# A change to a kernel

A Trainium2 kernel in Tile. Each change is traced through the code before it is run; then its result is given, and at the end why.

## The inputs

From the reference program:

~~~python
D_MODEL = 1024
BATCH = 1
SEQ = 512
DEPTH = 1
GRID_W = 64
CTX_LEN = 256
N_Q_HEADS = 8
N_KV_HEADS = 2
HEAD_DIM = 64
GROUP = N_Q_HEADS // N_KV_HEADS
ATTN_DIM = N_Q_HEADS * HEAD_DIM
KV_DIM = N_KV_HEADS * HEAD_DIM
CONV_DIM = D_MODEL - ATTN_DIM
MIX_DIM = ATTN_DIM + CONV_DIM
CONV_K = 3
OFF_K = ATTN_DIM
OFF_V = OFF_K + KV_DIM
OFF_B = OFF_V + KV_DIM
OFF_C = OFF_B + CONV_DIM
OFF_U = OFF_C + CONV_DIM
MIX_IN_DIM = OFF_U + CONV_DIM
D_FF = 2816
N_MOD = 9
ROPE_THETA = 10000.0
Q_BLOCK = 128
ATTN_SCALE = HEAD_DIM ** -0.5
EPS = 1e-6
D_MIX = D_MODEL
RET_HEADS = 4
RET_WIDTH = D_MIX // 2
RET_DK = RET_WIDTH // RET_HEADS
RET_DV = RET_WIDTH // RET_HEADS
GLA_HEADS = 4
GLA_WIDTH = D_MIX - RET_WIDTH
GLA_DV = GLA_WIDTH // GLA_HEADS
GLA_DK = GLA_DV // 2
GLA_RANK = 16
GLA_GATE_NORM = 16.0
CHUNK = 64
ROPE_BASE = 10000.0
N_KEYS = 128
N_EXPERTS = N_KEYS * N_KEYS
PEER_HEADS = 8
PEER_TOPK = 16
PEER_DQ = 256
PEER_BLOCK = 128
N_MOD_2 = 6
IN_COLS = sum(IN_SIZES)
def setup_inputs(seed=0):
    out = dict(first_inputs(seed))
    for name, value in second_inputs(seed + 1).items():
        if name != "x":
            out[name + "_2"] = value
    return out
def setup_inputs(seed=0):
    import zlib
    import numpy as np
    out = dict(_drawn_inputs(seed))
    spreads = {}
    factors = {'norm_ffn1': 4.836,
     'q_norm': 8.0,
     'k_norm': 8.0,
     'attn_out_norm': 3.888,
     'conv_out_norm': 3.896,
     'norm_ffn2': 5.283,
     'norm1_w_2': 5.11,
     'norm2_w_2': 4.561,
     'gla_gk_bias_f_2': 7.121,
     'gla_gk_bias_b_2': 7.716,
     'norm_f_w_2': 2.837}
    for name, (base, spread) in spreads.items():
        noise = np.random.default_rng([zlib.crc32(name.encode()), seed]).standard_normal(out[name].shape)
        drawn = base * np.exp(spread * noise) if base else spread * noise
        out[name] = __import__('jax').numpy.asarray(drawn.astype(out[name].dtype))
    for name, factor in factors.items():
        out[name] = (out[name] * factor).astype(out[name].dtype)
    return out
~~~

## The kernel

This version passes the check below. Parts that the changes do not touch are left out, as marked.

~~~python
from contextlib import ExitStack
import numpy as np
import concourse.bass as bass
import concourse.tile as tile
from concourse import mybir
F32 = mybir.dt.float32
F16 = mybir.dt.float16
U32 = mybir.dt.uint32
I32 = mybir.dt.int32
AF = mybir.ActivationFunctionType
ALU = mybir.AluOpType
AX = mybir.AxisListType.X
MUL, ADD, SUB = ALU.mult, ALU.add, ALU.subtract
P = 128
D = 1024
KT = 8
T = 512
NT = 4
TC = 256
DFF = 2816
NJ = 22
EPS = 1e-6
NEG = -3.0e38
WS = 64.0
AS = 0.125
# ... lines 26 to 32 stand in the diff
    i = np.arange(P)[None, :]
    f = np.float32
    c["ident"] = (i == j).astype(f)
    c["iota"] = np.broadcast_to(i, (P, P)).astype(f)
    c["le"] = (j <= i).astype(f)
    c["lemid"] = (j <= i).astype(f) - (j <= 63).astype(f)
    c["ge"] = (j >= i).astype(f)
    c["gemid"] = (j >= i).astype(f) - (j >= 64).astype(f)
    c["gt"] = (j > i).astype(f)
    c["lt"] = (j < i).astype(f)
    c["relf"] = np.maximum(i - j, 0).astype(f)
    c["relb"] = np.maximum(j - i, 0).astype(f)
    c["qdf"] = np.broadcast_to(i + 1, (P, P)).astype(f)
    c["qdb"] = np.broadcast_to(P - i, (P, P)).astype(f)
    c["kcol"] = np.concatenate([127 - j, j, 255 - j, 127 - j, j, 128 + j, 0 * j + 128, 0 * j], 1).astype(f)
    t = np.arange(T)
    row, col = (t // 64).astype(f), (t % 64).astype(f)
    def rope(nf):
        inv = (f(10000.0) ** (-np.arange(nf, dtype=f) / f(nf))).astype(f)
        ang = np.concatenate([row[:, None] * inv, col[:, None] * inv], 1).astype(f)
        return [a.reshape(NT, P, 2 * nf).transpose(1, 0, 2).reshape(P, -1).astype(f) for a in (np.cos(ang), np.sin(ang))]
    c["cos1"], c["sin1"] = rope(16)
    c["cos2"], c["sin2"] = rope(32)
    off, arrs, o = {}, [], 0
    for k, v in c.items():
        off[k] = (o, v.shape[1])
        o += v.shape[1]
        arrs.append(v)
# ... lines 61 to 75 left out
class Buf:
    def __init__(self, ap, off, n):
        self.ap, self.off, self.n = ap, off, n
    def f(self, *shape, at=0):
        n = int(np.prod(shape))
        assert at + n <= self.n
        return shp(self.ap[:, at:at + n], shape)
    def h(self, *shape, at=0):
        n = int(np.prod(shape))
        assert at % 2 == 0 and n % 2 == 0 and at + n <= 2 * self.n
        return shp(self.ap[:, at // 2:(at + n) // 2].bitcast(F16), shape)
    def u(self, *shape, at=0):
        n = int(np.prod(shape))
        return shp(self.ap[:, at:at + n].bitcast(U32), shape)
NARENA = 51900
def build(tc, A, cst, coff, out, stop=None, dbg=None):
# ... lines 92 to 95 left out
    psp = es.enter_context(tc.tile_pool(name="psp", bufs=1, space=bass.MemoryType.PSUM))
    drp = es.enter_context(tc.tile_pool(name="drp", bufs=1, space=bass.MemoryType.DRAM))
    es.enter_context(tc.manual_schedule())
    es.enter_context(nc.allow_non_contiguous_dma(reason="strided weight tiles"))
    V, S, G, PE, SP = nc.vector, nc.scalar, nc.gpsimd, nc.tensor, nc.sync
    arena = sb.tile([P, NARENA], F32, name="arena")
    holes = [(0, NARENA)]
    def al(n, top=False):
        n = -(-n // 8) * 8
        for i in (range(len(holes) - 1, -1, -1) if top else range(len(holes))):
            o, m = holes[i]
            if m >= n:
                if top:
                    holes[i] = (o, m - n)
                    b = Buf(arena[:, o + m - n:o + m], o + m - n, n)
                else:
                    holes[i] = (o + n, m - n)
                    b = Buf(arena[:, o:o + n], o, n)
                if holes[i][1] == 0:
                    holes.pop(i)
                return b
        raise MemoryError(f"arena: {n} wanted, {holes}")
    def fr(*bs):
        for b in bs:
            holes.append((b.off, b.n))
        holes.sort()
        i = 0
        while i + 1 < len(holes):
            if holes[i][0] + holes[i][1] == holes[i + 1][0]:
                holes[i] = (holes[i][0], holes[i][1] + holes[i + 1][1])
                holes.pop(i + 1)
            else:
                i += 1
    def room(n):
        return any(m >= n for _, m in holes)
    banks = [psp.tile([P, 512], F32, name=f"bank{i}") for i in range(8)]
    def checkpoint(name, ap):
        if dbg is not None and name in dbg:
# ... lines 134 to 137 left out
            G.dma_start(o, ap)
        if stop == name:
            raise Stop
    def mm(o, l, r, start=True, stop=True):
        PE.matmul(o, l, r, start=start, stop=stop)
    def tr(o, i):
        PE.transpose(o, i, (ident if i.dtype == F32 else ident16)[:i.shape[0], :i.shape[0]])
    def mm3(o, ws, xs, first=True, last=True):
        n = len(ws)
        for k in range(n):
            (wh, wl), (xh, xl) = ws[k], xs[k]
            mm(o, wh, xh, first and k == 0, False)
            mm(o, wh, xl, False, False)
            mm(o, wl, xh, False, last and k == n - 1)
    def act(o, i, f=AF.Copy, **kw):
        S.activation(o, i, f, **kw)
    flip = [0]
    def copy(o, i):
        flip[0] ^= 1
        if flip[0]:
            act(o, i)
        else:
            V.tensor_copy(o, i)
    def stt(o, a, s, b, op0, op1):
        V.scalar_tensor_tensor(o, a, s, b, op0=op0, op1=op1)
    def tt(o, a, b, op, e=None):
        (e or V).tensor_tensor(o, a, b, op=op)
    def tsc(o, a, s, op, s2=None, op2=None, e=None):
        if op2 is None:
            (e or V).tensor_scalar(o, a, s, None, op0=op)
        else:
            (e or V).tensor_scalar(o, a, s, s2, op0=op, op1=op2)
    W4 = {k: v[0] for k, v in A.items() if len(v.shape) == 4}
    W = {k: (v[0] if len(v.shape) == 3 and v.shape[0] == 1 else v) for k, v in A.items()}
    def cdma(o, key, eng=None):
        a, n = coff[key]
        (eng or S).dma_start(o, cst[:, a:a + n])
    NSTG, NSPL = 2, 5
    stg_free = [al(2048) for _ in range(NSTG)]
    raw_free = []
    spl_free = [al(2048) for _ in range(NSPL)]
    q_load, q_raw, q_split = [], [], []
    staged, ready = {}, {}
    def pump_load():
        while q_load and stg_free:
            key, fn = q_load.pop(0)
            staged[key] = stg_free.pop(0)
            fn(staged[key])
            q_split.append(key)
    def pump_raw():
        while q_raw and raw_free:
            key, fn = q_raw.pop(0)
            staged[key] = raw_free.pop(0)
            fn(staged[key])
    info = {}
    def pump_split(n=99):
        pump_load()
        while q_split and spl_free and n > 0:
            key = q_split.pop(0)
            b, s = staged.pop(key), spl_free.pop(0)
            m, sc_ = info[key]
            hi, lo = s.h(m), s.h(m, at=s.n)
            for c in range(0, m, 1024):
                e = min(c + 1024, m)
                act(hi[:, c:e], b.f(m)[:, c:e], scale=sc_)
                stt(lo[:, c:e], b.f(m)[:, c:e], sc_, hi[:, c:e], MUL, SUB)
            ready[key] = s
            stg_free.append(b)
            pump_load()
            n -= 1
    def need(key):
        while key not in ready:
            before = len(ready)
            pump_split(1)
# ... lines 212 to 216 left out
    def done_raw(key):
        raw_free.append(staged.pop(key))
        pump_raw()
    def done(key):
        spl_free.append(ready.pop(key))
    def ring(lst, n, size=2048):
        while len(lst) > n:
            fr(lst.pop())
        while len(lst) < n:
            lst.append(al(size))
    def wload(key, w, r0, nk, c0, ncol, scale=WS):
        src = w[r0:r0 + nk * P, c0:c0 + ncol].rearrange("(k p) c -> p k c", p=P)
        info[key] = (nk * ncol, scale)
        q_load.append((key, lambda b: SP.dma_start(b.f(nk, ncol), src)))
    def rload(key, eng):
        kind, c, h = key
        src = W["w_ada" if kind == "ada" else "w_mod_2"][512 * h:512 * h + 512, 512 * c:512 * c + 512]
        q_raw.append((key, lambda b: eng.dma_start(b.f(4, 512), src.rearrange("(k p) c -> p k c", p=P))))
    def wk(b, nk, ncol, c0, n=P):
        h, l = b.h(nk, ncol), b.h(nk, ncol, at=2048)
        return [(h[:, k, c0:c0 + n], l[:, k, c0:c0 + n]) for k in range(nk)]
    small = lambda n: al(n).f(n)
    ident, ones, iota = small(P), small(P), small(P)
    ident16 = al(64).h(P)
    vec, mods, mods2, sc, eps, mcol = small(256), small(144), small(96), small(32), small(8)[:, 0:1], small(64)
    rst = al(768).f(768)
    tmpb = [al(512) for _ in range(3)]
    tmps = [b.f(512) for b in tmpb]
    tmp = Rot(tmps)
    m3 = mods.rearrange("p (n j) -> p n j", j=2)
    m23 = mods2.rearrange("p (n j) -> p n j", j=2)
# ... lines 248 to 252 left out
    def vrow(t, name, ap, n):
        S.dma_start(rows[t][r[t]:r[t] + n, :], ap)
# ... lines 255 to 258 left out
    cdma(ident, "ident")
# ... lines 260 to 268 left out
    xtok, ctok = b_xt.f(NT, D), b_ct.f(2, D)
    for hh in range(2):
        SP.dma_start(xtok[:, 2 * hh:2 * hh + 2], A["x"][0, 256 * hh:256 * hh + 256].rearrange("(a p) d -> p a d", p=P))
    for ch in range(11):
        for g in range(2):
            wload(("f1", ch, g), W["w_ffn1_in"], 0, KT, DFF * g + 256 * ch, 256)
    for n in range(8):
        for hh in range(2):
            wload(("f1o", n, hh), W["w_ffn1_out"], 11 * P * hh, 11, P * n, P)
    ring(raw_free, 8)
    for c in (2, 0, 1, 3):
        if c == 3:
            pump_load()
            SP.dma_start(ctok, A["ctx"][0].rearrange("(a p) d -> p a d", p=P))
        for h in range(2):
            rload(("ada", c, h), SP)
# ... lines 285 to 295 left out
    V.tensor_copy(ident16, ident)
# ... lines 297 to 303 left out
    XA, XB, XC = slice(0, 256), slice(256, 512), slice(512, 768)
# ... lines 305 to 314 left out
        act(r_, b, AF.Sqrt, bias=eps, scale=1.0 / n)
# ... lines 316 to 338 left out
        for _ in modnorm_g(*args):
# ... lines 340 to 342 left out
    def step(g, n=1):
        for _ in range(n):
            if next(g, 1):
                return
    def drain(g):
        for _ in g:
# ... lines 349 to 356 left out
        return b.h(KT, n), b.h(KT, n, at=KT * n)
    hk = lambda h, cs=slice(None): [(h[0][:, k, cs], h[1][:, k, cs]) for k in range(h[0].shape[1])]
    b_x, b_c = al(4096), al(2048)
    xT, cT = b_x.f(KT, T), b_c.f(KT, TC)
# ... lines 361 to 442 left out
    b_h, b_hc = al(4096), al(2048)
    hx, hc = hpair(b_h, T), hpair(b_hc, TC)
# ... lines 445 to 461 left out
    def ffn(tag, ctx, hook, mid=None):
# ... lines 463 to 466 left out
        for ch in range(11):
            bs = [sets(), sets()]
            ws = [[wk(need((tag, ch, g)), KT, 256, P * jj) for g in range(2)] for jj in range(2)]
# ... lines 470 to 498 left out
    def ffn_out(tag, acts, ctx, gx, gc, hook, post, more=None, stat=None):
# ... lines 500 to 505 left out
        def evac(n, cs, b):
            x_, g = (cT[:, n], gc) if cs is XC else (xT[:, n, cs], gx)
# ... lines 508 to 526 left out
        ws = [wk(need((tag, n, hh)), 11, P, 0) for hh in range(2)]
# ... lines 528 to 554 left out
    for ch in (2, 3, 4, 5, 0, 1, 6, 7, "lr", 9, 8, 10, 11, 12, 13):
        c0, nc_ = (3584, 32) if ch == "lr" else (256 * ch, 256)
# ... lines 557 to 586 left out
    IW = 1.0 / WS
# ... lines 588 to 599 left out
    cdma(b_rp.f(128, at=128), "sin1", SP)
# ... lines 601 to 604 left out
    gbk = Rot(banks[4:6])
# ... lines 606 to 636 left out
        V.tensor_reduce(ss, t, axis=AX, op=ADD)
# ... lines 638 to 655 left out
        hnorm(b_kc.f(4, 64), 4, b_sm.f(4, at=48))
# ... lines 657 to 662 left out
        hnorm(x, 10, b_sm.f(10, at=12 * a))
# ... lines 664 to 731 left out
    def scores(a, h):
        g = h // 4
        q = qT[:, h, P * a:P * a + P]
        n, s_ = nm(), spair()
# ... lines 736 to 760 left out
        for st in range(6):
# ... lines 762 to 768 left out
    def attn_norm(a):
        at = b_at[a].f(512)
        st = ss4[:, a:a + 1]
        act(b_p[a % 4].f(512), at, AF.Square, accum_out=st)
        act(st, st, AF.Sqrt, bias=eps, scale=1.0 / 512)
# ... lines 774 to 814 left out
    b_h = al(4096)
    hx = hpair(b_h, T)
# ... lines 817 to 830 left out
    hxk = hk(hx)
# ... lines 832 to 881 left out
    cdma(b_r2.f(256, at=256), "sin2", SP)
# ... lines 883 to 925 left out
    def stat2(cs):
        r_ = r12[:, cs]
# ... lines 928 to 931 left out
    def norm2x(cs):
        drain(modnorm_g(xT[:, :, cs], r12[:, cs], 0, m23, 0, 0, hx[0][:, :, cs], hx[1][:, :, cs]))
# ... lines 934 to 955 left out
    def tokproj(name, h, tiles, evac):
        ws = units_of(name)
# ... lines 958 to 963 left out
    def to_act(dst, scale=IW, f=AF.Copy):
# ... lines 965 to 985 left out
    drain(tokproj("rk", hc, range(2), to_act(rkc, IW * RKS)))
# ... lines 987 to 990 left out
    for a, _ in enumerate(tokproj("rk", hx, range(NT), to_act(rk, IW * RKS))):
# ... lines 992 to 1005 left out
    for a, _ in enumerate(tokproj("rv", hx, range(NT), to_act(rv))):
# ... lines 1007 to 1044 left out
    for a, _ in enumerate(tokproj("rq", hx, range(NT), to_act(rq))):
# ... lines 1046 to 1052 left out
    for a, _ in enumerate(tokproj("rg", hx, range(NT), to_act(rg, IW, AF.Silu))):
# ... lines 1054 to 1087 left out
    for i in range(6):
        b = sb_()
        mm(b, LT[i // 4][:, P * (i % 4):P * (i % 4) + P], GU)
        act(t6[i // 2][:, i % 2], b, AF.Abs)
        tsc(la6[i], b, 0.0, ALU.min)
    drain(gkp)
    for i in range(3):
        act(t6[i], t6[i], AF.Exp, scale=-1.0)
    for i in range(3):
        act(t6[i], t6[i], AF.Ln, bias=1.0)
        o = lac if i == 0 else la[:, 2 * i - 2:2 * i]
        tt(o, o, t6[i], SUB)
    checkpoint("la", la)
    def head_out(c, o, gate, e):
        ef, st = e.f(512), rst[:, 512 + 4 * c:516 + 4 * c]
# ... lines 1103 to 1105 left out
        V.tensor_reduce(st, ev, axis=AX, op=ADD)
        act(st, st, AF.Sqrt, bias=eps, scale=1.0 / P)
        V.reciprocal(st, st)
        tt(ev, ov, st.unsqueeze(2).to_broadcast([P, 4, P]), MUL)
        tt(ef, ef, gate[:, c], MUL)
    def head_T(c, e, y):
        b = tb()
        for h in range(4):
            tr(b[:, P * h:P * h + P], e.f(4, P)[:, h])
        split(b.rearrange("p (h t) -> p h t", h=4), y[0][:, :, P * c:P * c + P], y[1][:, :, P * c:P * c + P])
    fr(*b_t6, b_L)
    b_yr = al(2048)
    yr = (b_yr.h(4, T), b_yr.h(4, T, at=4 * T))
    b_A, b_qd, b_e = [al(512) for _ in range(2)], [al(1024)], [al(512) for _ in range(2)]
    def ret_scores(c):
        b = sb_()
        for h in range(4):
            mm(b[:, P * h:P * h + P], kT[:, h, P * c:P * c + P], qT[:, h, P * c:P * c + P])
        tt(b_A[c % 2].f(4, P), hv(b), M, MUL)
    def ret_out(c):
        At, qd = b_A[c % 2].f(4, P), b_qd[0].f(2, 4, P)
        for d in range(2):
            tt(qd[:, d], qT[:, :, P * c:P * c + P], Q[:, d], MUL, G if d else V)
        o = banks[7]
        for h in range(4):
            oh = o[:, P * h:P * h + P]
            mm(oh, At[:, h], rv[:, c, P * h:P * h + P], True, False)
            mm(oh, qd[:, 0, h], SR(0, c)[:, h], False, False)
            mm(oh, qd[:, 1, h], SR(1, c)[:, h], False, True)
        head_out(c, o, rg, b_e[c % 2])
    def ret_chunks():
        ret_scores(0)
        yield
        for c in range(NT):
# ... lines 1140 to 1142 left out
            yield
            if c:
                head_T(c - 1, b_e[(c - 1) % 2], yr)
            yield
        head_T(3, b_e[1], yr)
    rc = ret_chunks()
    step(rc)
    for _ in tokproj("gk", hx, range(NT), to_act(gk)):
        step(rc)
    units_done("gk")
    w = need(("in", 8))
    for p in range(2):
        b = pb()
        mm3(b, wk(w, KT, 256, P * p), hk(hx))
        act(gqT[:, p], b, scale=IW * 0.125)
        step(rc, 2)
    done(("in", 8))
    pump_split(1)
    drain(rc)
    fr(*b_A, *b_qd, b_qT, b_kT, b_rv, b_rg, b_M, b_Q, *bSR.values())
# ... lines 1163 to 1166 left out
    gvc, gv, gkT = b_gvc.f(2, 512), b_gv.f(NT, 512), b_gkT.f(2, T)
    bSG = {(0, 0): al(512), (1, 3): al(512)}
    SG = lambda d, c: bSG[d, c].f(2, 256)
    for b in bSG.values():
        G.memset(b.f(512), 0.0)
    b_kd = [al(512) for _ in range(2)]
    b_ds = al(16)
    ds_ = b_ds.f(2, 4, 2)
    def gla_ctx_k():
        for d in range(2):
            e = sb_()
            for a in range(2):
                two = a == d
                mm(e[:, 256 * a:256 * a + 256], T_gt if d == 0 else T_lt, lac[:, a, 256 * d:256 * d + 256], True, not two)
                if two:
                    mm(e[:, 256 * a:256 * a + 256], ones, lac[:, 1 - a, 256 * d:256 * d + 256], False, True)
            act(b_kd[d].f(512), e, AF.Exp, scale=1.0 / 16)
            tt(b_kd[d].f(512), b_kd[d].f(512), b_gkc.f(512), MUL)
    def gla_ctx_s():
        for d in range(2):
            kd, b = b_kd[d].f(2, 256), sb_()
            for p in range(2):
                for a in range(2):
                    mm(b[:, 256 * p:256 * p + 256], kd[:, a, P * p:P * p + P], gvc[:, a, 256 * p:256 * p + 256], a == 0, a == 1)
            bv = b.rearrange("p (a v) -> p a v", a=2)
            for a in range(2):
                copy(SG(d, 0 if d == 0 else 3)[64 * a:64 * a + 64, :, P * a:P * a + P], bv[64 * a:64 * a + 64, :, P * a:P * a + P])
    def gk_T(p):
        b = tb()
        for a in range(NT):
            tr(b[:, P * a:P * a + P], gk[:, a, P * p:P * p + P])
        copy(gkT[:, p], b)
    def gla_sums():
        b = tb()
        for c in range(NT):
            for d in range(2):
                for p in range(2):
                    q = 8 * d + 2 * c + p
                    mm(b[:, q:q + 1], la[:, c, 256 * d + P * p:256 * d + P * p + P], ones[:, 0:1])
        act(b_ds.f(16), b[:, 0:16], AF.Exp, scale=1.0 / 16)
    def gla_states():
        for i in range(3):
            for d in range(2):
                c = i if d == 0 else 3 - i
                b, kd = sb_(), b_kd[d].f(256)
                mm(b[:, 0:256], T_gt if d == 0 else T_lt, la[:, c, 256 * d:256 * d + 256])
                act(kd, b[:, 0:256], AF.Exp, scale=1.0 / 16)
                tt(kd, kd, gk[:, c], MUL)
            yield
            for d in range(2):
                c = i if d == 0 else 3 - i
                u, kd = sb_(), b_kd[d].f(256)
                for p in range(2):
                    mm(u[:, 256 * p:256 * p + 256], kd[:, P * p:P * p + P], gv[:, c, 256 * p:256 * p + 256])
# ... lines 1221 to 1223 left out
                G.memset(SG(d, n_), 0.0)
                for p in range(2):
                    for a in range(2):
                        hp, cp = slice(64 * a, 64 * a + 64), slice(P * a, P * a + P)
                        stt(SG(d, n_)[hp, p, cp], SG(d, c)[hp, p, cp], ds_[hp, d, c, p:p + 1], uv[hp, p, cp], MUL, ADD)
            yield
    gla_ctx_k()
    for i, _ in enumerate(tokproj("gv", hc, range(2), to_act(gvc))):
        gk_T(i)
    for i, _ in enumerate(tokproj("gv", hx, range(NT), to_act(gv))):
# ... lines 1234 to 1238 left out
    fr(b_gvc, b_gkc, b_lac, b_hc)
# ... lines 1240 to 1244 left out
    step(gs)
    for _ in tokproj("gg", hx, range(NT), to_act(gg, IW, AF.Silu)):
        step(gs)
    units_done("gg")
    drain(gs)
    fr(b_gk, *b_kd, b_ds)
    b_yg = al(2048)
    yg = (b_yg.h(4, T), b_yg.h(4, T, at=4 * T))
    b_A, b_km, b_qm = ([al(1024) for _ in range(2)] for _ in range(3))
    b_X = [al(n) for n in (512, 512, 256, 256)]
    X = [b.f(2, 2, P) for b in b_X[:2]]
    Xk = [b.f(2, P) for b in b_X[2:]]
    for b in (*b_A, *b_km):
        G.memset(b.f(1024), 0.0)
    def gla_keys(c):
        cs = slice(P * c, P * c + P)
        km, qm = b_km[c % 2].f(2, 2, 2, P), b_qm[c % 2].f(2, 2, 2, P)
        for d in range(2):
            b = tb()
            for p in range(2):
                mm(b[:, 256 * p:256 * p + 256], la[:, c, 256 * d + P * p:256 * d + P * p + P], T_f if d == 0 else T_b)
            bv = b.rearrange("p (q k i) -> p q k i", q=2, k=2)
            act(X[d], bv, AF.Exp, scale=1.0 / 16)
            act(Xk[d], bv[:, :, 0, :], AF.Exp, scale=-1.0 / 16)
            tt(qm[:, d], gqT[:, :, cs].unsqueeze(2).to_broadcast([P, 2, 2, P]), X[d], MUL)
            for a in range(2):
                hp = slice(64 * a, 64 * a + 64)
                tt(km[hp, d, :, a], gkT[hp, :, cs], Xk[d][hp], MUL, G)
    def gla_scores(c):
        Am, km, qm = b_A[c % 2].f(2, 4, P), b_km[c % 2].f(2, 2, 2, P), b_qm[c % 2].f(2, 2, 2, P)
        for d in range(2):
            b = sb_()
            for p in range(2):
                for a in range(2):
                    mm(b[:, 256 * p + P * a:256 * p + P * a + P], km[:, d, p, a], qm[:, d, p, 0])
            mask = (T_le if d == 0 else T_ge).bitcast(U32).unsqueeze(1).to_broadcast([P, 4, P])
            V.copy_predicated(Am[:, d], mask, hv(b))
    def gla_out(c):
        Am, qm = b_A[c % 2].f(2, 4, P), b_qm[c % 2].f(2, 2, 2, P)
        o = banks[7]
        for p in range(2):
            op = o[:, 256 * p:256 * p + 256]
            mm(op, qm[:, 0, p, 1], SG(0, c)[:, p], True, False)
            mm(op, qm[:, 1, p, 1], SG(1, c)[:, p], False, False)
            for a in range(2):
                h = 2 * p + a
                mm(o[:, P * h:P * h + P], Am[:, 0, h], gv[:, c, P * h:P * h + P], False, False)
                mm(o[:, P * h:P * h + P], Am[:, 1, h], gv[:, c, P * h:P * h + P], False, a == 1)
        head_out(c, o, gg, b_e[c % 2])
    def gla_chunks():
        for c0 in (0, 2):
            gla_keys(c0)
            gla_keys(c0 + 1)
            yield
# ... lines 1299 to 1301 left out
            yield
            gla_scores(c0 + 1)
            gla_out(c0)
            yield
            gla_out(c0 + 1)
            yield
            head_T(c0, b_e[0], yg)
        head_T(3, b_e[1], yg)
    tsc(mcv[:, 2, :], m23[:, 16:24, 0], IW, MUL)
    gc_ = gla_chunks()
    step(gc_)
    for n in range(KT):
        w = wk(need(("wout", n // 2)), KT, 256, P * (n % 2))
        b = pb()
        mm3(b, w[0:4], hk(yr))
        stt(xT[:, n], b, mcv[:, 2, n:n + 1], xT[:, n], MUL, ADD)
        step(gc_)
    drain(gc_)
    checkpoint("yg", yg[0])
    fr(*b_A, *b_km, *b_qm, *b_e, b_yr, b_gv, b_gg, b_la, b_gqT, b_gkT, *b_X, *bSG.values(), b_T, b_gu, b_lg)
    coef(0, "norm2", m23, 4, 0)
    b_kk, b_ks = al(2 * 1024), al(2 * 1024)
    kkT, ks = b_kk.f(2, 8, P), b_ks.f(2, 8, P)
    for i, nm_ in enumerate(("peer_k1_2", "peer_k2_2")):
        SP.dma_start(ks[:, i], W4[nm_].rearrange("h n d -> n h d"))
    def wout(n, cs):
        w = wk(need(("wout", n // 2)), KT, 256, P * (n % 2))
        b = pb()[:, 0:256]
        mm3(b, w[4:8], hk(yg, cs))
        stt(xT[:, n, cs], b, mcv[:, 2, n:n + 1], xT[:, n, cs], MUL, ADD)
        ssq(rst[:, cs], xT[:, n, cs], n == 0)
    for n in range(KT):
        wout(n, XA)
    na = None
    for n in range(KT):
        wout(n, XB)
        if n % 2:
            done(("wout", n // 2))
        if n == 2:
            rstd(rst[:, XA], D, banks[7])
            na = modnorm_x(XA, 0, m23, 3, 0)
        if na:
            step(na, 2)
    drain(na)
    fr(b_yg)
    checkpoint("x5", b_x.f(4096))
    for i in range(2):
        for hh in range(2):
            b = tb()
            for h in range(4):
                tr(b[:, P * h:P * h + P], ks[:, i, 4 * hh + h])
            copy(kkT[:, i, 4 * hh:4 * hh + 4], b.rearrange("p (h n) -> p h n", h=4))
    fr(b_ks)
# ... lines 1355 to 1367 stand in the diff
    def dn_load():
        e = se[0]
        if e < NE:
            SP.dma_start(b_dn[e % 2].f(D), W["peer_down_2"][P * e:P * e + P, :])
            se[0] += 1
    def s_tr():
        e = se[1]
        se[1] += 1
        if e >= NE:
            return
        dn, dt_ = b_dn[e % 2].f(D), b_DT[e % 2]
        dh, dl = dt_.h(KT, P), dt_.h(KT, P, at=1024)
        for i in range(2):
            b = trp()
            for k in range(4):
# ... lines 1383 to 1402 stand in the diff
    b_V, b_I, b_TS, b_PO = al(NV), al(NV), al(NV // 2), al(NV // 2)
    Vt, It = b_V.f(NT, 8, 32), b_I.u(NT, 8, 32)
    TS, PO = b_TS.f(NT, 8, 16), b_PO.u(NT, 8, 16)
    b_s = [al(512) for _ in range(4)]
# ... lines 1407 to 1447 stand in the diff
        drain(modnorm_x(XB, 0, m23, 3, 0))
    for h in range(8):
        w = need(("wq", h))
        qs = b_q[0].f(2, T)
        bs, ws = [gbk(), gbk()], [wk(w, KT, 256, P * i) for i in range(2)]
# ... lines 1453 to 1467 stand in the diff
            for a in range(2):
                for i in range(2):
# ... lines 1470 to 1483 stand in the diff
    ring(spl_free, 0)
    ring(stg_free, 3, 1024)
    ring(spl_free, 2, 1024)
    for gr in range(NGR):
        for c in range(4):
            for i in range(2):
                wload(("up", gr, c, i), W["peer_up_2"], 1024 * gr + 512 * i, 4, 256 * c, 256, scale=US)
    b_g, b_i, b_if = al(NT * P), al(NT * P), al(NV // 2)
    gw, i12, If = b_g.f(NT, 16, 8), b_i.h(2, NT, P), b_if.h(NT, 2, 16, 8)
    b_mx, b_pf, b_ij, b_i4 = al(NT * 8), [al(256) for _ in range(4)], al(1024), al(256)
    mx = b_mx.f(NT * 8)
    ts_ = b_TS.f(NT * 8, 16)
    pos, pa, pb_, pt_ = (b.h(NT * P) for b in b_pf)
    iotaj, iota4 = b_ij.h(16, P), b_i4.h(P, 4)
    G.tensor_copy(iotaj, iota[:, 0:16].unsqueeze(2).to_broadcast([P, 16, P]))
    G.tensor_copy(iota4, iota.unsqueeze(2).to_broadcast([P, P, 4]))
    V.tensor_copy(pos.rearrange("p (a k h) -> p a k h", a=NT, k=16), PO.rearrange("p a h k -> p a k h"))
# ... lines 1501 to 1535 stand in the diff
            b16 = b.bitcast(F16)
            for i in range(2):
                tr(b16[:, P * i:P * i + P], i12[:, 1 - i, a])
            tr(b[:, 256:256 + P], gw[:, a].rearrange("p k h -> p (k h)"))
# ... lines 1540 to 1552 stand in the diff
        Gs = b_Gs[nb % 2].f(P, 32)
# ... lines 1554 to 1630 stand in the diff
        wt[e] = (sg[e].h(ND), sg[e].h(ND, at=ND))
        split(t, *wt[e])
        if e % 4 == 3:
# ... lines 1634 to 1649 stand in the diff
            ws = []
            for e in range(GE):
                u = us[e // 4]
                ws.append([u.h(4, 256, at=at)[:, e % 4, P * (k % 2):P * (k % 2) + P] for at in (0, 1024)])
            mm3(b[:, 0:ND], ws, [wt[GE * gr + e] for e in range(GE)])
# ... lines 1655 to 1682 stand in the diff
    b_ot = [al(D) for _ in range(2)]
    for a in range(NT):
        o = b_ot[a % 2].f(D)
        st = rst[:, 4 * a:4 * a + 4]
        pr = [banks[4 * (a % 2)], banks[4 * (a % 2) + 1]]
        for i in range(2):
            for k in range(4):
                tr(pr[i][:, P * k:P * k + P], xT[:, 4 * i + k, P * a:P * a + P])
            act(o[:, 512 * i:512 * i + 512], pr[i], AF.Square, accum_out=st[:, i:i + 1])
        tt(st[:, 0:1], st[:, 0:1], st[:, 1:2], ADD)
        act(st[:, 0:1], st[:, 0:1], AF.Sqrt, bias=eps, scale=1.0 / D)
        V.reciprocal(st[:, 0:1], st[:, 0:1])
        for i in range(2):
            stt(o[:, 512 * i:512 * i + 512], pr[i], st[:, 0:1], b_gn.f(D)[:, 512 * i:512 * i + 512], MUL, MUL)
        SP.dma_start(out[0, P * a:P * a + P, :], o)
    es.close()
_INS = ["x", "c", "ctx", "c_ctx", "w_ada", "b_ada", "norm_ffn1", "w_ffn1_in", "w_ffn1_out", "norm_mix", "w_mix_in",
        "q_norm", "k_norm", "conv_w", "attn_out_norm", "conv_out_norm", "w_mix_out", "norm_ffn2", "w_ffn2_in",
        "w_ffn2_out", "final_norm", "c_2", "ctx_2", "c_ctx_2", "w_mod_2", "b_mod_2", "norm1_w_2", "norm2_w_2", "w_in_2",
        "ret_decay_f_2", "ret_decay_b_2", "gla_gk_up_f_2", "gla_gk_bias_f_2", "gla_gk_up_b_2", "gla_gk_bias_b_2",
        "w_out_2", "peer_w_q_2", "peer_k1_2", "peer_k2_2", "peer_down_2", "peer_up_2", "norm_f_w_2"]
def kernel(**inputs):
    import concourse.bacc as _bacc
    from concourse.bass_utils import run_bass_kernel_spmd as _run
    nc = _bacc.Bacc("TRN2", target_bir_lowering=False, num_devices=1)
    arrays, args = {}, {}
# ... lines 1709 to 1715 left out
    out = nc.dram_tensor("out_0_dram", (1, T, D), F32, kind="ExternalOutput").ap()
# ... lines 1717 to 1720 left out
~~~

## The check

Each version is built for the chip and then run in the instruction-level simulator with its race detector on. The run must end, and the outputs must be finite and agree with the reference within bounds. A version can fail by a data race, a semaphore race, a deadlock, NaN or inf, wrong values, a read of memory that it has not written, or a refusal by the build. The simulator fills memory that was never written with NaN and refuses most reads of bytes that still belong to an earlier tile. Tile gives a tile its slot at its first write; tiles of one tag take their slots in the order in which the code first writes them, while other ready work may be reordered; a deadlock over slots is found when the kernel is built.

## Change 1, to the kernel above

~~~diff
--- before.py
+++ after.py
@@ -26,7 +26,8 @@
 US = 4.0
 GS = 16.0
 GW = 32768.0
-NPRE = 30
+EX = 32
+NPRE, NRES, LEAD = 36, 8, 14
 def constants():
     c = {}
     j = np.arange(P)[:, None]
@@ -1355,13 +1356,15 @@
     hxk = hk(hx)
     tsc(mcv[:, 2, :], m23[:, 40:48, 0], 1.0 / (US * GS), MUL)
     g2c = mcv[:, 2, :]
-    T0, ND, NB = P, T - P, (T - P) // 32
+    T0, ND, NB = P + EX, T - P - EX, (T - P - EX) // 32
     NE, GE = P, 8
     NGR = NE // GE
     ring(spl_free, 2)
     b_DT = [al(1024) for _ in range(2)]
     b_dn = [al(1024) for _ in range(2)]
-    sg, se = {}, [0, 0, 0]
+    sscr = drp.tile([NPRE - NRES, P, ND], F32, name="sscr")
+    b_sp = [al(ND) for _ in range(3)]
+    sg, se, trb = {}, [0, 0, 0, 0], []
     Xd = [(h_[:, T0:], l_[:, T0:]) for h_, l_ in hxk]
     trp = Rot(banks[0:3])
     sbk = Rot(banks[3:5])
@@ -1383,20 +1386,37 @@
                 tr(b[:, P * k:P * k + P], dn[:, P * (4 * i + k):P * (4 * i + k) + P])
             bv = b.rearrange("p (k e) -> p k e", k=4)
             act(dh[:, 4 * i:4 * i + 4], bv, scale=WS)
-            stt(dl[:, 4 * i:4 * i + 4], bv, WS, dh[:, 4 * i:4 * i + 4], MUL, SUB)
+            trb.append((dl[:, 4 * i:4 * i + 4], bv, dh[:, 4 * i:4 * i + 4]))
         dn_load()
-    def s_mm():
+    def s_lo():
+        while trb:
+            dl, bv, dh = trb.pop(0)
+            stt(dl, bv, WS, dh, MUL, SUB)
+    def s_mm(half):
         e = se[2]
-        se[2] += 1
         dt_ = b_DT[e % 2]
         dh, dl = dt_.h(KT, P), dt_.h(KT, P, at=1024)
-        b = sbk()
-        mm3(b[:, 0:ND], [(dh[:, k], dl[:, k]) for k in range(KT)], Xd)
-        sg[e] = al(ND, top=True)
-        act(sg[e].f(ND), b[:, 0:ND], AF.Gelu, scale=IW)
-    def s_step():
-        s_tr()
-        s_mm()
+        if half == 0:
+            sb_now[0] = sbk()
+        b, ks_ = sb_now[0], range(4 * half, 4 * half + 4)
+        mm3(b[:, 0:ND], [(dh[:, k], dl[:, k]) for k in ks_], [Xd[k] for k in ks_], half == 0, half == 1)
+        if half == 0:
+            return
+        se[2] += 1
+        if NRES <= e < NPRE:
+            o = b_sp[e % 3].f(ND)
+            act(o, b[:, 0:ND], AF.Gelu, scale=IW)
+            SP.dma_start(sscr[e - NRES], o)
+        else:
+            sg[e] = al(ND, top=True)
+            act(sg[e].f(ND), b[:, 0:ND], AF.Gelu, scale=IW)
+    sb_now = [None]
+    pieces = (s_tr, lambda: s_mm(0), s_lo, lambda: s_mm(1))
+    def sp(n=1):
+        for _ in range(n):
+            if se[2] < NPRE:
+                pieces[se[3] % 4]()
+                se[3] += 1
     for _ in range(2):
         dn_load()
     NV = NT * 8 * 2 * 16
@@ -1407,41 +1427,39 @@
     b_cd = [al(2 * 56) for _ in range(4)]
     b_q = [al(1024)]
     sr, cr = Rot(b_s), Rot(b_cd)
-    def top16(v, i, x):
-        V.max(v[:, 0:8], x)
-        V.max_index(i[:, 0:8], v[:, 0:8], x)
-        V.match_replace(x, v[:, 0:8], x, NEG)
-        V.max(v[:, 8:16], x)
-        V.max_index(i[:, 8:16], v[:, 8:16], x)
+    def top16(two):
+        for half in range(2):
+            c_ = slice(8 * half, 8 * half + 8)
+            for v, i, x in two:
+                V.max(v[:, c_], x)
+            yield
+            for v, i, x in two:
+                V.max_index(i[:, c_], v[:, c_], x)
+            yield
+            if half == 0:
+                for v, i, x in two:
+                    V.match_replace(x, v[:, c_], x, NEG)
+                yield
     ROWS = ((0, 1, 16, 0), (1, 1, 8, 16), (2, 2, 5, 24), (4, 4, 3, 34), (8, 8, 1, 46))
-    bgq, cands = [], []
+    def first(h, a0, sv):
+        for a in range(2):
+            yield from top16([(Vt[:, a0 + a, h, 16 * i:16 * i + 16], It[:, a0 + a, h, 16 * i:16 * i + 16], sv[:, a, i])
+                              for i in range(2)])
+        cd = cr().f(2, 56)
+        for a in range(2):
+            for r0, nr, nc_, o in ROWS:
+                v1, v2 = Vt[:, a0 + a, h, r0:r0 + nr], Vt[:, a0 + a, h, 16:16 + nc_]
+                tt(cd[:, a, o:o + nr * nc_].rearrange("p (r c) -> p r c", r=nr), v1.unsqueeze(2).to_broadcast([P, nr, nc_]),
+                   v2.unsqueeze(1).to_broadcast([P, nr, nc_]), ADD, G)
+        bgq.insert(min(1, len(bgq)), top16([(TS[:, a0 + a, h], PO[:, a0 + a, h], cd[:, a, 0:54]) for a in range(2)]))
+    bgq = []
     def bg(n):
-        for _ in range(min(n, len(bgq))):
-            bgq.pop(0)()
-    def second(h, a, cd):
-        top16(TS[:, a, h], PO[:, a, h], cd)
-    def first(h, a, sv):
-        for i in range(2):
-            top16(Vt[:, a, h, 16 * i:16 * i + 16], It[:, a, h, 16 * i:16 * i + 16], sv[:, i])
-        if a % 2:
-            cd = cr().f(2, 56)
-            for r0, nr, nc_, o in ROWS:
-                for r_ in range(2) if nr > 1 and nc_ > 1 else (None,):
-                    aa = slice(a - 1, a + 1) if r_ is None else slice(a - 1 + r_, a + r_)
-                    c_ = cd if r_ is None else cd[:, r_:r_ + 1]
-                    v1, v2 = Vt[:, aa, h, r0:r0 + nr], Vt[:, aa, h, 16:16 + nc_]
-                    o_ = c_[:, :, o:o + nr * nc_]
-                    if nr > 1 and nc_ > 1:
-                        v1, v2, o_ = v1[:, 0], v2[:, 0], o_[:, 0]
-                        tt(o_.rearrange("p (r c) -> p r c", r=nr), v1.unsqueeze(2).to_broadcast([P, nr, nc_]),
-                           v2.unsqueeze(1).to_broadcast([P, nr, nc_]), ADD, G)
-                    else:
-                        n = nr * nc_
-                        tt(o_, v1 if nr > 1 else v1.to_broadcast([P, 2, n]), v2 if nc_ > 1 else v2.to_broadcast([P, 2, n]), ADD, G)
-            for i in range(2):
-                cands.append((h, a - 1 + i, cd[:, i, 0:54]))
-        while len(cands) > 2 or (cands and a % 2 == 0):
-            second(*cands.pop(0))
+        while n and bgq:
+            g_ = bgq[0]
+            if next(g_, 1):
+                bgq.remove(g_)
+            else:
+                n -= 1
     gbk = Rot(banks[5:8])
     def finish_h():
         rstd(rst[:, XB], D, banks[7])
@@ -1453,15 +1471,23 @@
         if h == 0:
             for cs in (XA, XB):
                 kouter([(bs[i][:, cs], ws[i], hk(hx, cs)) for i in range(2)], finish_h if cs is XA else None)
+        else:
+            mm3(bs[0], ws[0], hxk)
+        act(qs[:, 0], bs[0], scale=IW)
+        pump_split(1)
+        if h == 0:
             s_tr()
-        for i in range(2):
-            if h:
-                mm3(bs[i], ws[i], hxk)
-            act(qs[:, i], bs[i], scale=IW)
+            s_lo()
+        sp()
+        bg(6)
+        if h:
+            mm3(bs[1], ws[1], hxk)
+        act(qs[:, 1], bs[1], scale=IW)
         done(("wq", h))
-        pump_split(1)
-        bg(2)
-        s_step()
+        sp()
+        bg(6)
+        sp()
+        bg(6)
         for aa in range(2):
             b = gbk()
             bv = b.rearrange("p (a i n) -> p a i n", a=2, i=2)
@@ -1470,14 +1496,11 @@
                     mm(bv[:, a, i], qs[:, i, P * (2 * aa + a):P * (2 * aa + a) + P], kkT[:, i, h])
             sv = sr().f(2, 2, P)
             act(sv, bv)
-            for a in range(2):
-                bgq.append(lambda h=h, a=2 * aa + a, s_=sv[:, a]: first(h, a, s_))
-        bg(2)
+            bgq.append(first(h, 2 * aa, sv))
+            bg(6)
     while bgq:
-        s_step()
-        bg(2)
-    for c_ in cands:
-        second(*c_)
+        sp()
+        bg(4)
     checkpoint("h2", hx[0])
     fr(*b_s, *b_cd, *b_q, b_kk)
     ring(stg_free, 0)
@@ -1501,35 +1524,48 @@
     V.tensor_copy(mx, ts_[:, :, 0])
     tt(ts_, ts_, mx.unsqueeze(2).to_broadcast([P, NT * 8, 16]), SUB)
     act(ts_, ts_, AF.Exp)
+    sp()
     for a in range(NT):
         V.tensor_copy(If[:, a], It[:, a].rearrange("p h (i j) -> p i j h", i=2))
-    s_step()
+    sp()
     tsc(pa, pos, 16.0, ALU.is_ge)
-    for thr in (24.0, 29.0, 34.0, 37.0, 40.0, 43.0):
+    for n, thr in enumerate((24.0, 29.0, 34.0, 37.0, 40.0, 43.0)):
         stt(pa, pos, thr, pa, ALU.is_ge, ADD)
+        if n % 3 == 2:
+            sp()
     tsc(pt_, pos, -45.0, ADD, 0.0, ALU.max)
     tt(pa, pa, pt_, ADD)
     tsc(pb_, pa, 16.0, MUL)
     for m_, c_ in ((8.0, 8.0), (5.0, 14.0), (3.0, 22.0), (1.0, 38.0)):
         tsc(pt_, pa, m_, MUL, c_, ADD)
         tt(pb_, pb_, pt_, ALU.min)
+    sp()
     tt(pb_, pos, pb_, SUB)
     V.tensor_reduce(mx, ts_, axis=AX, op=ADD)
     V.reciprocal(mx, mx)
     for a in range(NT):
         tt(gw[:, a], TS[:, a].rearrange("p h k -> p k h"), b_mx.f(NT, 8)[:, a:a + 1].to_broadcast([P, 16, 8]), MUL)
+    sp()
     fr(b_V, b_I)
-    b_eq, b_ix, b_hk = al(1024), al(P), [al(4 * 64) for _ in range(2)]
+    b_eq, b_ix, b_hk = al(1024), al(P + EX), [al(4 * 64) for _ in range(2)]
     eq = b_eq.h(16, P)
+    ix = [b_ix.ap[:, 0:P].bitcast(I32), b_ix.ap[:, P:P + EX].bitcast(I32)]
+    ix1 = tmps[2][:, 0:P].bitcast(I32)
     def decode(a):
         for i, ps_ in enumerate((pa, pb_)):
             x_ = ps_[:, P * a:P * a + P].unsqueeze(1)
             tt(eq, iotaj, x_.to_broadcast([P, 16, P]), ALU.is_equal)
+            sp()
             eq4 = b_eq.h(16, 16, 8)
             tt(eq4, eq4, If[:, a, i].unsqueeze(2).to_broadcast([P, 16, 16, 8]), MUL)
             for n in (8, 4, 2):
                 tt(eq[:, 0:n], eq[:, 0:n], eq[:, n:2 * n], ADD)
+            sp()
             tt(i12[:, i, a], eq[:, 0], eq[:, 1], ADD)
+        if a < 2:
+            t = tmps[a][:, 0:P]
+            stt(t, i12[:, 0, a], 128.0, i12[:, 1, a], MUL, ADD)
+            V.tensor_copy(ix[0] if a == 0 else ix1, t)
         if a:
             hk_ = b_hk[a % 2].h(4, P)
             b = gbk()
@@ -1540,13 +1576,9 @@
             act(hk_[:, 0:2], b16[:, 0:256].rearrange("p (i t) -> p i t", i=2))
             act(hk_[:, 2], b[:, 256:256 + P], scale=GW)
             stt(hk_[:, 3], b[:, 256:256 + P], GW, hk_[:, 2], MUL, SUB)
-        else:
-            t = tmp()[:, 0:P]
-            stt(t, i12[:, 0, a], 128.0, i12[:, 1, a], MUL, ADD)
-            V.tensor_copy(b_ix.ap[:, 0:P].bitcast(I32), t)
     gscr = drp.tile([NB, P, P, 32], F32, name="gscr")
     b_Gs = [al(4096) for _ in range(2)]
-    b_oh = [al(2 * 4 * P) for _ in range(3)]
+    b_oh = [al(2 * 4 * P) for _ in range(4)]
     ohr = Rot(b_oh)
     gpend = []
     def gates_out(b, nb, q):
@@ -1554,77 +1586,117 @@
         act(Gs[:, :, 4 * q:4 * q + 4], b.rearrange("p (t i) -> p i t", t=4), scale=1.0 / GW)
         if q == 7:
             SP.dma_start(gscr[nb], Gs)
+    def gates_flush():
+        while gpend:
+            gates_out(*gpend.pop(0))
     def gates(a, hook):
         hk_ = b_hk[a % 2].h(4, P)
-        for q in range(32):
-            b_ = ohr()
-            oh, gh = b_.h(2, P, 4), b_.h(2, P, 4, at=8 * P)
-            bc = lambda i: hk_[:, i:i + 2, 4 * q:4 * q + 4].unsqueeze(2).to_broadcast([P, 2, P, 4])
-            tt(oh, iota4.unsqueeze(1).to_broadcast([P, 2, P, 4]), bc(0), ALU.is_equal)
-            tt(gh, oh[:, 1:2].to_broadcast([P, 2, P, 4]), bc(2), MUL)
-            if gpend:
-                gates_out(*gpend.pop())
+        for q0_ in range(EX // 4 if a == 1 else 0, 32, 2):
+            two = []
+            bc = lambda q, i: hk_[:, i:i + 2, 4 * q:4 * q + 4].unsqueeze(2).to_broadcast([P, 2, P, 4])
+            for q in (q0_, q0_ + 1):
+                b_ = ohr()
+                oh, gh = b_.h(2, P, 4), b_.h(2, P, 4, at=8 * P)
+                tt(oh, iota4.unsqueeze(1).to_broadcast([P, 2, P, 4]), bc(q, 0), ALU.is_equal)
+                two.append((q, oh, gh))
+            for q, oh, gh in two:
+                tt(gh, oh[:, 1:2].to_broadcast([P, 2, P, 4]), bc(q, 2), MUL)
+            gates_flush()
+            for q, oh, gh in two:
+                b = gbk()
+                for r_ in range(4):
+                    for i in range(2):
+                        mm(b[:, P * r_:P * r_ + P], oh[:, 0, :, r_], gh[:, i, :, r_], i == 0, i == 1)
+                t_ = P * a + 4 * q - T0
+                gpend.append((b, t_ // 32, t_ % 32 // 4))
+            hook()
+    NS = P // EX
+    b_acc, b_ac, b_gx = [al(D), al(D)], al(P + EX), al(EX)
+    b_row = [al(D) for _ in range(3)]
+    ac = [b_ac.f(P), b_ac.f(EX, at=P)]
+    def spread():
+        for s_ in range(NS):
+            o = slice(EX * s_, EX * s_ + EX)
+            S.dma_start(ix[1][o], ix1[0:EX, o])
+            S.dma_start(b_gx.f(EX)[o], gw[0:EX, 1].rearrange("p k h -> p (k h)")[:, o])
+    def acc_init(g_):
+        for q in range(2):
             b = gbk()
-            for r_ in range(4):
+            for k in range(4):
                 for i in range(2):
-                    mm(b[:, P * r_:P * r_ + P], oh[:, 0, :, r_], gh[:, i, :, r_], i == 0, i == 1)
-            gpend.append((b, 4 * (a - 1) + q // 8, q % 8))
-            hook(q)
-    def ghook(q):
-        if q % 6 == 3 and se[2] < NPRE:
-            s_step()
-        if q % 4 == 1:
-            pump_split(1)
-    s_step()
+                    x_ = hx[i][:, 4 * q + k, 0:P] if g_ == 0 else hx1.h(2, KT, P)[:, i, 4 * q + k]
+                    mm(b[:, P * k:P * k + P], x_, ident16, i == 0, i == 1)
+            copy(b_acc[g_].f(D)[:, 512 * q:512 * q + 512], b)
+    def gen_fetch():
+        nr = len(b_row)
+        jobs_ = [(u, g_, j) for u in range(2) for g_ in range(2) for j in range((P, EX)[g_])]
+        def issue(n):
+            if n < len(jobs_):
+                u, g_, j = jobs_[n]
+                G.indirect_dma_start(out=b_row[n % nr].f(D), out_offset=None,
+                                     in_=W["peer_up_2" if u else "peer_down_2"],
+                                     in_offset=bass.IndirectOffsetOnAxis(ap=ix[g_][:, j:j + 1], axis=0))
+        for n in range(nr):
+            issue(n)
+        for n, (u, g_, j) in enumerate(jobs_):
+            row, acc, c_ = b_row[n % nr].f(D), b_acc[g_].f(D), ac[g_]
+            if u == 0:
+                V.scalar_tensor_tensor(row, row, 1.0, acc, op0=MUL, op1=MUL, accum_out=c_[:, j:j + 1])
+            elif j == 0:
+                act(c_, c_, AF.Gelu)
+                tt(c_, c_, gw[:, 0].rearrange("p k h -> p (k h)") if g_ == 0 else b_gx.f(EX), MUL)
+                tsc(acc, row, c_[:, 0:1], MUL)
+            else:
+                stt(acc, row, c_[:, j:j + 1], acc, MUL, ADD)
+            issue(n + nr)
+            yield
+    b_fo = al(EX)
+    fold = b_fo.f(EX)
+    V.tensor_reduce(fold, ident.rearrange("p (s t) -> p t s", t=EX), axis=AX, op=ADD)
+    fetch = gen_fetch()
+    nf = [0]
+    def fetch_to(n):
+        while nf[0] < n:
+            step(fetch)
+            nf[0] += 1
+    gcnt = [0]
+    def ghook():
+        gcnt[0] += 1
+        sp(1 if gcnt[0] % 4 == 0 else 2)
+        if gcnt[0] > 4 and gcnt[0] % 2:
+            fetch_to(nf[0] + 1)
+    decode(0)
+    acc_init(0)
     decode(1)
-    s_step()
-    for a in (2, 3, 0):
+    spread()
+    gates(1, ghook)
+    gates_flush()
+    hx1 = al(1024)
+    for i in range(2):
+        V.tensor_copy(hx1.h(2, KT, NS, EX)[:, i], hx[i][:, :, P:T0].unsqueeze(2).to_broadcast([P, KT, NS, EX]))
+    acc_init(1)
+    fr(hx1)
+    for a in (2, 3):
         decode(a)
-        gates((a - 1) % 4, ghook)
-    gates_out(*gpend.pop())
+        gates(a, ghook)
+        gates_flush()
     fr(*b_Gs, *b_oh, *b_hk, b_i, b_eq, b_mx, b_if, b_TS, b_PO, b_ij, b_i4, *b_pf)
     ring(spl_free, 10 - len(ready), 1024)
-    b_acc, b_ac = al(D), al(P)
-    b_row = [al(D) for _ in range(3)]
-    for q in range(2):
-        b = gbk()
-        for k in range(4):
-            for i in range(2):
-                mm(b[:, P * k:P * k + P], hx[i][:, 4 * q + k, 0:P], ident16, i == 0, i == 1)
-        copy(b_acc.f(D)[:, 512 * q:512 * q + 512], b)
-    def gen_fetch():
-        acc, ac = b_acc.f(D), b_ac.f(P)
-        ix = b_ix.ap[:, 0:P].bitcast(I32)
-        nr = len(b_row)
-        def issue(n):
-            if n < 2 * P:
-                G.indirect_dma_start(out=b_row[n % nr].f(D), out_offset=None,
-                                     in_=W["peer_down_2" if n < P else "peer_up_2"],
-                                     in_offset=bass.IndirectOffsetOnAxis(ap=ix[:, n % P:n % P + 1], axis=0))
-        for n in range(nr):
-            issue(n)
-        for n in range(2 * P):
-            row = b_row[n % nr].f(D)
-            j = n % P
-            if n < P:
-                V.scalar_tensor_tensor(row, row, 1.0, acc, op0=MUL, op1=MUL, accum_out=ac[:, j:j + 1])
-            elif j == 0:
-                act(ac, ac, AF.Gelu)
-                tt(ac, ac, gw[:, 0].rearrange("p k h -> p (k h)"), MUL)
-                tsc(acc, row, ac[:, 0:1], MUL)
-            else:
-                stt(acc, row, ac[:, j:j + 1], acc, MUL, ADD)
-            issue(n + nr)
-            yield
     b_Gt = [al(4 * ND) for _ in range(2)]
     wt = {}
     def load_gates(gr, hf):
         if gr < NGR:
             SP.dma_start(b_Gt[hf].f(NB, 4, 32),
                          gscr[:, :, GE * gr + 4 * hf:GE * gr + 4 * hf + 4, :].rearrange("b p i t -> p b i t"))
+    def s_back(e):
+        if NRES <= e < NPRE and e not in sg:
+            sg[e] = al(ND, top=True)
+            SP.dma_start(sg[e].f(ND), sscr[e - NRES])
     def w_prep(e):
         if e >= NE:
             return
+        s_back(e)
+        s_back(e + GE)
         gt = b_Gt[e // 4 % 2].f(NB, 4, 32)[:, :, e % 4, :]
         t = tmp()[:, 0:ND]
         stt(t.rearrange("p (b t) -> p b t", t=32), sg[e].f(NB, 32), GS, gt, MUL, MUL)
@@ -1634,16 +1706,20 @@
             load_gates(e // GE + 1, e // 4 % 2)
     load_gates(0, 0)
     load_gates(0, 1)
-    fetch = gen_fetch()
-    while se[2] < GE:
-        s_step()
+    while se[2] < NPRE:
+        sp()
+        if se[3] % 4 == 0:
+            pump_split(1)
     for e in range(GE):
         w_prep(e)
         pump_split(1)
-    cred = 0.0
+    n0, ntot = nf[0], 2 * (P + EX)
+    nst = NGR * KT
+    wts = [1 if st < NPRE - GE - LEAD or st > NE - GE - LEAD else 2.6 for st in range(nst - 3)] + [0] * 3
+    plan = [n0 + round((ntot - n0) * sum(wts[:st + 1]) / sum(wts)) for st in range(nst)]
     for gr in range(NGR):
         for k in range(KT):
-            left = NGR * KT - 8 - (gr * KT + k)
+            st = gr * KT + k
             if k % 2 == 0:
                 us = [need(("up", gr, k // 2, i)) for i in range(2)]
             b = gbk()
@@ -1655,28 +1731,35 @@
             if k % 2:
                 for i in range(2):
                     done(("up", gr, k // 2, i))
-            cred += (NE - se[2]) / max(left, 1)
-            go_ = se[2] < NE and cred >= 1
+            go_ = se[2] < min(NE, GE * (gr + 1) + k + LEAD)
             if go_:
                 s_tr()
+                s_mm(0)
+                s_lo()
             stt(xT[:, k, T0:], b[:, 0:ND], g2c[:, k:k + 1], xT[:, k, T0:], MUL, ADD)
             if go_:
-                s_mm()
-                cred -= 1
+                s_mm(1)
             w_prep(GE * (gr + 1) + k)
-            step(fetch, 2)
+            fetch_to(plan[st])
             pump_split(1)
         fr(*[sg.pop(GE * gr + e) for e in range(GE)])
-    for _ in range(2 * P):
-        step(fetch)
-    for q in range(2):
-        b = banks[q]
-        for k in range(4):
-            tr(b[:, P * k:P * k + P], b_acc.f(D)[:, P * (4 * q + k):P * (4 * q + k) + P])
-        for k in range(4):
-            kk = 4 * q + k
-            stt(xT[:, kk, 0:P], b[:, P * k:P * k + P], m23[:, 40 + kk, 0:1], xT[:, kk, 0:P], MUL, ADD)
-    fr(b_h, *b_DT, *b_dn, *b_Gt, *b_row, b_acc)
+    fetch_to(ntot)
+    step(fetch)
+    for g_, nt_ in ((0, P), (1, EX)):
+        for q in range(2):
+            b = banks[2 * g_ + q]
+            for k in range(4):
+                kk = 4 * q + k
+                a_ = b_acc[g_].f(D)[:, P * kk:P * kk + P]
+                if g_ == 0:
+                    tr(b[:, P * k:P * k + P], a_)
+                else:
+                    mm(b[:, EX * k:EX * k + EX], a_, fold)
+            for k in range(4):
+                kk = 4 * q + k
+                o = xT[:, kk, P * g_:P * g_ + nt_]
+                stt(o, b[:, nt_ * k:nt_ * k + nt_], m23[:, 40 + kk, 0:1], o, MUL, ADD)
+    fr(b_h, *b_DT, *b_dn, *b_Gt, *b_row, *b_acc, *b_sp)
     checkpoint("x6", b_x.f(4096))
     b_gn = al(D)
     S.dma_start(b_gn.f(D), A["norm_f_w_2"].unsqueeze(0).to_broadcast([P, D]))
~~~

### Trace

1. Hunks in order.
- Constants: EX=32, NPRE=36, NRES=8, LEAD=14.
- Peer set-up: T0=160, ND=352, NB=11; new DRAM `sscr` [28,128,352], three `b_sp`, list `trb`, fourth counter in `se`.
- `s_tr`/`s_lo`/`s_mm(half)`: the low-half split is deferred; a score bank is held over two halves; e in 8..35 is spilled.
- `top16`/`first` become generators, which `bg` steps. The head loop is reordered around `sp()` and `bg(6)`.
- Decode: `b_ix` is 160 wide, `ix1` lives in `tmps[2]`. Gates go in pairs with four `b_oh`.
- Fetch: two groups, 128 tokens and 32 tokens spread four ways, with `spread`, `acc_init`, `hx1`, `fold`.
- Main loop: `s_back`, `plan`, the `go_` rule. Tail: fold and add for both groups.

2. Does `s_mm(0)` read a low half that `s_lo` has not written? `pieces = (s_tr, lambda: s_mm(0), s_lo, lambda: s_mm(1))`, and mm3 reads `wl` in half 0. At h=0 a separate `s_tr()` then `s_lo()` runs before the first `sp()`. So se[1]=1 and se[2]=0 when pieces begin: s_tr handles e=1 into b_DT[1], s_mm(0) reads e=0 in b_DT[0], s_lo finishes e=1, s_mm(1) completes e=0. Middle trip: s_tr 21, matmuls 20. The main loop keeps the order `s_tr(); s_mm(0); s_lo(); s_mm(1)`. At the end s_tr for 128 returns early and `trb` is empty. The one-block lead covers the low halves.

3. Is a bank overwritten while held? trp has banks 0..2 and s_tr takes two, so the second s_tr takes the third and the first. `s_lo` is emitted before the next s_tr in every four pieces, so no bank is reissued with its low split unread. Score banks 3 and 4 alternate per e; the held group has start only at half 0, k=0 and stop only at half 1. Other work between uses 5..7 (gbk) or 0..2. The Trainium skill's PSUM page says `first_mm` clears bits over its own bank only, so the interposed groups do not disturb it.

4. Does the pump end on a whole set? `while se[2] < NPRE: sp()` stops right after s_mm(1) with e=35, so se[3]%4==0, se[1]=37 and the main loop starts on a clean set.

5. Top-16 generators. top16 yields 3+2=5 times. first yields 10, then inserts the candidates' top16 at position 1 and ends; `next(g_,1)` returns 1, the generator is removed, and the candidates run next. One (h, aa) costs 15 yields, one head 30. Each later head makes five `bg(6)` calls, 30 yields. Head 0 clears 12, leaving 18; head 1's first three calls clear exactly 18 before its first new `sv`. At most two of four `sv` slots are pending. `cd` is consumed before the next first builds one. Each x gets max, index, replace, max, index in that order. ROWS offsets 0,16,24,34,46 end at 54. Row (8,8,1): [P,8,1] both operands. The results match the former ones.

6. Head loop: `pump_split(1)` now precedes `done`. spl has two buffers; head h holds one, the other takes h+1. bs[0] and bs[1] are both taken at the start, banks 5 and 6 at h=0, leaving bank 7 to `finish_h`. The `aa` banks are taken only after both qs evacuations are emitted.

7. Spill. e=8 writes sscr[0], e=35 sscr[27]; 28 slots. b_sp[e%3] is reused after three. Is each spilled tile back before use? Pre-loop w_prep(0..7) calls s_back(8..15); step st calls w_prep(8+st), s_back(16+st); st=19 loads 35. e>=36: `go_` holds when se[2] < st+22; st=15 does 36, thereafter se[2]=st+22 after the step, while w_prep wants st+8. At st=105, e=126 and at st=106, e=127. All present before their w_prep. sscr is a pool tile, so write and read are ordered by tracked dependencies.

8. Gates. a=1 starts at q=8: t_=128+32-160=0. a=3, q=31: 348, giving nb=10, q=7. All eleven blocks go out, each after eight q's, and `gates_flush` runs before the next decode takes a gbk bank. In a pair two banks pend; the flush is emitted before two more are taken from three, so the reused bank has its reader first. Four `b_oh` give reuse after two pairs.

9. Indices. `ix1 = tmps[2]`: does `tmp()` overwrite it? decode uses `tmps[a]` with a<2, `sp` takes none, and `spread()` follows decode(1) directly; w_prep's tmp comes later and the write is tracked against the DMA. spread fills partitions 32s..32s+31 of ix[1] and b_gx for s=0..3: all 128 written. Partition 32s+t, column j is token 128+t, slot 32s+j; b_gx uses the same (k h) order as i12.

10. acc for group 1: hx1 column 32s+t is token 128+t, matching. `hx1` is assigned before acc_init(1); acc_init(0) takes the other branch. Is acc[1] ready before job 128? Hooks with gcnt 5,7,9,11 in gates(1) run 4 jobs; acc_init(1) follows. gates(2), (3) bring it to 20. Fetch starts with ix[0], written in decode(0).

11. Fetch arithmetic: 320 jobs; u=0 fills c_ columns 0..127 and 0..31, then u=1, j==0 applies Gelu and gate and overwrites acc. Row slots: issue(n+3) follows the read of slot n%3. plan ends at 320, then one step exhausts it. `fold[p,t]` is 1 where p%32==t; a_.T @ fold sums the four partials to [128,32]. Output columns 128:160 join T0=160 exactly, no gap and no overlap.

12. Operand rules. Each new V op reads at most one PSUM input. The G `tt` in `first` touches only SBUF: cd, Vt. `ix[1]`, `b_gx` move by DMA, SBUF to SBUF. ND=352 fits one bank and is even for the f16 views; at=128 in b_ac of 160 holds 32.

13. Space at the gates peak, in words, from printed lines: xT and hx 8192, small tables and rst and tmps about 3352, DT/dn 4096, sp 1056, sg 2816, stg/spl 5120, index buffers about 6640, Gs 8192, oh 4096, acc/ac/gx/row/fo 5344, hx1 1024: about 49,900 of 51,900. The main loop holds at most about 30 sg (10,560) after Gs is gone, about 49,400. The old version's loop, with some 34 sg of 384, was at much the same level. The remainder (names in left-out lines, fragments) cannot be formed; no refusal follows from the printed lines.

14. Weighing: no fault found. The riskiest new access is s_mm(0) reading the low half before the same round's s_lo; the extra `s_tr()` and `s_lo()` at h==0 close it. The residual doubt is arena space or fragmentation around `hx1` and `b_row`, which would be a build refusal. The forecast is a pass.

Verdict before the run: it passes the check (chance of passing: 79 in 100).

### Result

The version passed the check.

## Why change 1 passed

A near version produced NaN or inf:

~~~text
NonfiniteError: arena_65 has 76 nonfinite elements, 0.16867897727272727%
~~~

From that version to this one:

~~~diff
--- before.py
+++ after.py
@@ -1393,11 +1393,15 @@
             dl, bv, dh = trb.pop(0)
             stt(dl, bv, WS, dh, MUL, SUB)
-    def s_mm():
+    def s_mm(half):
         e = se[2]
-        se[2] += 1
         dt_ = b_DT[e % 2]
         dh, dl = dt_.h(KT, P), dt_.h(KT, P, at=1024)
-        b = sbk()
-        mm3(b[:, 0:ND], [(dh[:, k], dl[:, k]) for k in range(KT)], Xd)
+        if half == 0:
+            sb_now[0] = sbk()
+        b, ks_ = sb_now[0], range(4 * half, 4 * half + 4)
+        mm3(b[:, 0:ND], [(dh[:, k], dl[:, k]) for k in ks_], [Xd[k] for k in ks_], half == 0, half == 1)
+        if half == 0:
+            return
+        se[2] += 1
         if NRES <= e < NPRE:
             o = b_sp[e % 3].f(ND)
@@ -1407,8 +1411,10 @@
             sg[e] = al(ND, top=True)
             act(sg[e].f(ND), b[:, 0:ND], AF.Gelu, scale=IW)
+    sb_now = [None]
+    pieces = (s_tr, lambda: s_mm(0), s_lo, lambda: s_mm(1))
     def sp(n=1):
         for _ in range(n):
             if se[2] < NPRE:
-                (s_tr, s_lo, s_mm)[se[3] % 3]()
+                pieces[se[3] % 4]()
                 se[3] += 1
     for _ in range(2):
@@ -1581,4 +1587,7 @@
         if q == 7:
             SP.dma_start(gscr[nb], Gs)
+    def gates_flush():
+        while gpend:
+            gates_out(*gpend.pop(0))
     def gates(a, hook):
         hk_ = b_hk[a % 2].h(4, P)
@@ -1593,6 +1602,5 @@
             for q, oh, gh in two:
                 tt(gh, oh[:, 1:2].to_broadcast([P, 2, P, 4]), bc(q, 2), MUL)
-            while gpend:
-                gates_out(*gpend.pop(0))
+            gates_flush()
             for q, oh, gh in two:
                 b = gbk()
@@ -1655,5 +1663,5 @@
     def ghook():
         gcnt[0] += 1
-        sp(1 if gcnt[0] % 4 else 2)
+        sp(1 if gcnt[0] % 4 == 0 else 2)
         if gcnt[0] > 4 and gcnt[0] % 2:
             fetch_to(nf[0] + 1)
@@ -1663,4 +1671,5 @@
     spread()
     gates(1, ghook)
+    gates_flush()
     hx1 = al(1024)
     for i in range(2):
@@ -1671,6 +1680,5 @@
         decode(a)
         gates(a, ghook)
-    while gpend:
-        gates_out(*gpend.pop(0))
+        gates_flush()
     fr(*b_Gs, *b_oh, *b_hk, b_i, b_eq, b_mx, b_if, b_TS, b_PO, b_ij, b_i4, *b_pf)
     ring(spl_free, 10 - len(ready), 1024)
@@ -1701,5 +1709,5 @@
     while se[2] < NPRE:
         sp()
-        if se[3] % 2:
+        if se[3] % 4 == 0:
             pump_split(1)
     for e in range(GE):
@@ -1727,8 +1735,9 @@
             if go_:
                 s_tr()
+                s_mm(0)
                 s_lo()
             stt(xT[:, k, T0:], b[:, 0:ND], g2c[:, k:k + 1], xT[:, k, T0:], MUL, ADD)
             if go_:
-                s_mm()
+                s_mm(1)
             w_prep(GE * (gr + 1) + k)
             fetch_to(plan[st])
~~~

The place most easily broken is the three-bank rotation `gbk = Rot(banks[5:8])` around `gpend`. After the last pair of `gates(1, ghook)`, two banks hold gates not yet copied out. `acc_init(1)` then takes two banks and `decode(2)` one. The added `gates_flush()` directly after `gates(1, ghook)` evacuates both pending banks first.

The near version had no flush there. `acc_init(1)` took the third bank, then the q=30 bank; `decode(2)` took the q=31 bank. Its transposes through `b.bitcast(F16)` wrote f16 key indices there, and `gates_out` later read those bytes as F32.

The message fits: 76 elements at 0.16867897727% means 45056 = 128*352, a [128, ND] tile. Likely it is a `wt` tile: an f16 index of 64 (0x5400) in a word's high half reads as about 2^41, or 2^26 after the 1/GW scale. Multiplied by GS and `sg`, that can overflow f16. The first 128 words of the bank are one token's gates, column 92, so a single column holds at most 128 bad values, and 76 fits. The message does not name the tile or its writer.

The rule is from the code: a rotated bank must be read before its next user is written.

On a chip. No chip run of this version is shown, and a pass in the simulator leaves that open.

The trace in hindsight. Step 8 decided it: "`gates_flush` runs before the next decode takes a gbk bank". It did not name `acc_init(1)`, the first user to reach a pending bank, but the same flush covers it.

Recounted: 24+32+32 = 88 q's fill 11 blocks; hooks give 4+8+8 = 20 early fetches; 320 jobs match `ntot`; `go_` reaches e=127 at st=106.

Step 14 ranks the low half read by `s_mm(0)` as riskiest; the near version's fault lay in the gate banks instead. Step 13 rested on an incomplete space sum; the pass settles that the arena fits.

To carry over. When a change delays the evacuation of rotated PSUM banks, count every later taker of that rotation, across phase boundaries too, and check that each pending bank is read before it comes round again.
